# A change to a kernel

A Trainium2 kernel in Tile for eight cores. Each change is traced through the code before it is run; then its result is given, and at the end why.

## The inputs

From the reference program:

~~~python
D_MODEL = 4096
BATCH = 1
SEQ = 256
DEPTH = 1
HEAD_DIM = 128
N_HEADS = D_MODEL // HEAD_DIM
N_HEADS_A = N_HEADS // 2
N_HEADS_B = N_HEADS - N_HEADS_A
D_A = N_HEADS_A * HEAD_DIM
D_B = N_HEADS_B * HEAD_DIM
D_MIX = D_A + D_B
DILATED_PATTERNS = ((128, 1), (512, 4), (2048, 16))
Q_BLOCK = 128
NSA_KV_HEADS = 2
NSA_GROUP = N_HEADS_B // NSA_KV_HEADS
D_KV_B = NSA_KV_HEADS * HEAD_DIM
CMP_BLOCK = 32
CMP_STRIDE = 16
CMP_HIDDEN = 2 * HEAD_DIM
SLC_BLOCK = 64
SLC_TOP = 16
SLC_LOCAL = 2
WIN_B = 512
NORM_EPS = 1e-6
kernel_name = 'hybrid_dilated_nsa_block'
_drawn_inputs = setup_float32
def setup_float32(seed: int = 0) -> dict:
    key = jax.random.key(0)
    ks = jax.random.split(key, 14)
    d_in = sum(_in_widths())
    f = CMP_BLOCK * HEAD_DIM
    nrm = jax.random.normal
    return {
        'x': nrm(ks[0], (BATCH, SEQ, D_MODEL), jnp.float32),
        'norm_g': 1.0 + 0.02 * nrm(ks[1], (DEPTH, D_MODEL), jnp.float32),
        'w_in': nrm(ks[2], (DEPTH, D_MODEL, d_in), jnp.float32) * D_MODEL ** -0.5,
        'cmp_k_pe': 0.1 * nrm(ks[3], (DEPTH, CMP_BLOCK, HEAD_DIM), jnp.float32),
        'cmp_k_w1': nrm(ks[4], (DEPTH, f, CMP_HIDDEN), jnp.float32) * f ** -0.5,
        'cmp_k_w2': nrm(ks[5], (DEPTH, CMP_HIDDEN, HEAD_DIM), jnp.float32) * CMP_HIDDEN ** -0.5,
        'cmp_v_pe': 0.1 * nrm(ks[6], (DEPTH, CMP_BLOCK, HEAD_DIM), jnp.float32),
        'cmp_v_w1': nrm(ks[7], (DEPTH, f, CMP_HIDDEN), jnp.float32) * f ** -0.5,
        'cmp_v_w2': nrm(ks[8], (DEPTH, CMP_HIDDEN, HEAD_DIM), jnp.float32) * CMP_HIDDEN ** -0.5,
        'out_g_a': 1.0 + 0.02 * nrm(ks[9], (DEPTH, D_A), jnp.float32),
        'out_g_b': 1.0 + 0.02 * nrm(ks[10], (DEPTH, D_B), jnp.float32),
        'w_out': nrm(ks[11], (DEPTH, D_MIX, D_MODEL), jnp.float32) * D_MIX ** -0.5,
        'final_g': 1.0 + 0.02 * nrm(ks[12], (D_MODEL,), jnp.float32),
    }
def setup_float32(seed=0):
    import zlib
    import numpy as np
    out = dict(_drawn_inputs(seed))
    spreads = {}
    factors = {'norm_g': 3.205,
     'cmp_k_pe': 8.0,
     'out_g_a': 30.867,
     'out_g_b': 32.096,
     'final_g': 8.297,
     'cmp_v_pe': 5.465}
    for name, (base, spread) in spreads.items():
        noise = np.random.default_rng([zlib.crc32(name.encode()), seed]).standard_normal(out[name].shape)
        drawn = base * np.exp(spread * noise) if base else spread * noise
        out[name] = jnp.asarray(drawn.astype(out[name].dtype))
    for name, factor in factors.items():
        out[name] = (out[name] * factor).astype(out[name].dtype)
    return out
def setup_inputs():
    return {k: jnp.asarray(v).astype(jnp.bfloat16) for k, v in setup_float32(0).items()}
~~~

## The kernel

This version passes the check below.

~~~python
import math
import numpy as np
import concourse.bass as bass
from concourse import mybir
from concourse.libnrt import PhysicalAddress, get_dma_mask_from_physical, logical_to_physical_core_id
F32 = mybir.dt.float32
BF16 = mybir.dt.bfloat16
ALU = mybir.AluOpType
ACT = mybir.ActivationFunctionType
AX = mybir.AxisListType
ET = mybir.EngineType
NEG = -1.0e30
EPS = 1e-6
QA, KA, VA, ZA, QB, KV, ZB, GB = 0, 2048, 4096, 6144, 8192, 10240, 11776, 13824
CORES = ("core_a", "core_b", "hbm")
def input_shard_spec():
    return {
        "x": (None, None, CORES),
        "norm_g": (None, CORES),
        "cmp_k_pe": (None, CORES, None),
        "cmp_k_w1": (None, CORES, None),
        "cmp_v_pe": (None, CORES, None),
        "cmp_v_w1": (None, CORES, None),
        "out_g_a": (None, CORES),
        "out_g_b": (None, CORES),
        "w_out": (None, None, CORES),
        "final_g": (CORES,),
    }
def _slopes():
    sl = (2.0 ** (-8.0 * np.arange(1, 17) / 16)).astype(np.float32).reshape(8, 1, 2)
    return np.ascontiguousarray(np.broadcast_to(sl, (8, 128, 2)))
def kernel(tc, ins, outs):
    nc = tc.nc
    x, w_in, w_out, out = ins["x"], ins["w_in"], ins["w_out"], outs[0]
    sl_np = _slopes()
    sl_d = nc.inline_tensor(sl_np, name="slope_const")
    pe_, dve, act, pool, sp = nc.tensor, nc.vector, nc.scalar, nc.gpsimd, nc.sync
    groups = [list(range(8))]
    with (
        tc.sbuf_pool(name="sb", bufs=1) as sb,
        tc.sbuf_pool(name="wp", bufs=33) as wp,
        tc.sbuf_pool(name="tmp", bufs=3) as tp,
        tc.psum_pool(name="ps", bufs=8) as pp,
        tc.manual_schedule(),
    ):
        def bank(dt=F32):
            t = pp.tile([128, 512 if dt == F32 else 1024], dt, name="bank", tag="bank")
            return t
        xn = sb.tile([128, 2, 512], BF16, name="xn")
        ng = sb.tile([128, 4], BF16, name="ng")
        x_s = [sb.tile([128, 130 if p == 3 else 128], F32, name=f"x_s{p}") for p in range(4)]
        x_all = [sb.tile([128, 8, 130 if p == 3 else 128], F32, name=f"x_all{p}") for p in range(4)]
        idf = sb.tile([128, 128], F32, name="idf")
        idb = sb.tile([128, 128], BF16, name="idb")
        onesb = sb.tile([128, 128], BF16, name="onesb")
        rows = sb.tile([128, 128], BF16, name="rows")
        hg = sb.tile([128, 4, 128], BF16, name="hg")
        pc = sb.tile([128, 4, 128], BF16, name="pc")
        cols = sb.tile([128, 12], F32, name="cols")
        mA = sb.tile([128, 384], F32, name="mA")
        mC = sb.tile([128, 2, 15], F32, name="mC")
        cend = sb.tile([128, 2, 15], F32, name="cend")
        rvis = sb.tile([128, 2], F32, name="rvis")
        slp = sb.tile([128, 2], F32, name="slp")
        jrow = sb.tile([128, 384], F32, name="jrow")
        mB = sb.tile([128, 384], F32, name="mB")
        biasA = sb.tile([128, 2, 384], F32, name="biasA")
        biasB = sb.tile([128, 2, 384], F32, name="biasB")
        biasC = sb.tile([128, 2, 30], F32, name="biasC")
        warm = sb.tile([128, 512], BF16, name="warm")
        rr = sb.tile([128, 2], F32, name="rr")
        mhalf = sb.tile([128, 2], F32, name="mhalf")
        R = sb.tile([128, 256], F32, name="R")
        gates = sb.tile([128, 2, 6], F32, name="gates")
        w1 = sb.tile([128, 2, 4, 256], BF16, name="w1")
        w2 = sb.tile([128, 2, 2, 128], BF16, name="w2")
        gfin = sb.tile([128, 512], BF16, name="gfin")
        kv_s = sb.tile([128, 2, 192], BF16, name="kv_s")
        kv_all = sb.tile([128, 2, 1536], BF16, name="kv_all")
        kvg = sb.tile([128, 2, 4, 128], BF16, name="kvg")
        kwT = sb.tile([128, 2, 256], BF16, name="kwT")
        cT = sb.tile([128, 2, 2, 272], BF16, name="cT")
        rl = sb.tile([128, 2, 4, 30], BF16, name="rl")
        h_s = sb.tile([128, 120], F32, name="h_s")
        h_all = sb.tile([128, 8, 120], F32, name="h_all")
        kcmpT = sb.tile([128, 15], BF16, name="kcmpT")
        vcmp = sb.tile([128, 128], BF16, name="vcmp")
        qbT = sb.tile([128, 2, 256], BF16, name="qbT")
        qaT = sb.tile([128, 2, 256], BF16, name="qaT")
        kaT = sb.tile([128, 2, 256], BF16, name="kaT")
        va = sb.tile([128, 2, 256], BF16, name="va")
        I32 = mybir.dt.int32
        cntA, dist, dmod = biasA[:, 1, :], biasA[:, 0, :].bitcast(I32), biasB[:].bitcast(I32)
        oT = sb.tile([128, 2, 256], F32, name="oT")
        hitA = oT[:].rearrange("p a c -> p (a c)")[:, 0:384]
        y_s = [sb.tile([128, 130], F32, name=f"y_s{i}") for i in range(4)]
        y_all = [sb.tile([128, 8, 130], F32, name=f"y_all{i}") for i in range(4)]
        rab = sb.tile([128, 2, 2], F32, name="rab")
        tmpo = sb.tile([128, 2, 512], F32, name="tmpo")
        u_all = [sb.tile([128, 8, 259], F32, name=f"u_all{i}") for i in range(2)]
        shared = [t[:] for t in x_all] + [kv_all[:], h_all[:]] + [t[:] for t in y_all] + [t[:] for t in u_all]
        with tc.collective(replica_groups=groups, shared_outs=shared, sems=15) as cc:
            dve.memset(warm[:], 0.0)
            dve.memset(rows[:], 0.0)
            pool.memset(idf[:], 1.0)
            pool.affine_select(out=idf[:], in_=idf[:], pattern=[[-1, 128]], compare_op=ALU.is_equal,
                               fill=0.0, base=0, channel_multiplier=1)
            pool.tensor_copy(idb[:], idf[:])
            def after(inst, first, reason):
                tc.add_manual_dep(
                    inst.ins, first.ins.name,
                    mybir.DependencyInfo(mybir.DependencyClass.Sync, mybir.DependencyReason.DATA),
                    reason=reason)
            last = []
            DEPTH = 4
            def dma(out_ap, in_ap, paced=True):
                d = sp.dma_start(out=out_ap, in_=in_ap)
                if paced:
                    if len(last) >= DEPTH:
                        after(d, last[-DEPTH], "pace")
                    last.append(d)
                return d
            def kslice(t, i):
                return t.rearrange("(r q p) c -> q p r c", q=4, p=128)[i // 2, :, 4 * (i % 2):4 * (i % 2) + 4, :]
            def wtile():
                return wp.tile([128, 4, 262], BF16, name="wc", tag="wc")
            def wload(c0, i):
                t = wtile()
                dma(t[:, :, 0:256], kslice(w_in[0, :, bass.ds(c0, 256)], i))
                return t
            apid = act.partition_id()
            sp.dma_start(out=xn[:, :, 0:128], in_=x[0, :, 0:128].rearrange("(t p) c -> p t c", p=128))
            sp.dma_start(out=ng[:], in_=ins["norm_g"][0, :].rearrange("(k p) -> p k", p=128))
            sp.dma_start(out=xn[:, :, 128:512], in_=x[0, :, 128:512].rearrange("(t p) c -> p t c", p=128))
            pid = sp.partition_id()
            vpid = dve.partition_id()
            first = {ET.SP: sp.snap((8 - pid) >> 3)}
            vhalf = nc.s_assert_within(vpid >> 2, 0, 1, skip_runtime_bounds_check_because="core index is below 8")
            p256 = sp.snap(pid * 256)
            p192 = sp.snap(pid * 192 + (KV - 64))
            wA = [[wtile()], [], [], []]
            last.append(act.dma_start(out=wA[0][0][:, :, 0:256],
                                      in_=kslice(w_in[0, :, bass.ds(act.snap(apid * 256 + VA), 256)], 0)))
            qb0 = wtile()
            act.dma_start(out=qb0[:, 0:2, 0:256],
                          in_=kslice(w_in[0, :, bass.ds(act.snap(apid * 256 + QB), 256)], 0)[:, 0:2, :])
            act.dma_start(out=rows[0:2, :], in_=ins["out_g_a"][0, :].rearrange("(k p) -> k p", p=128))
            act.dma_start(out=rows[2:4, :], in_=ins["out_g_b"][0, :].rearrange("(k p) -> k p", p=128))
            act.dma_start(out=rows[4:8, :], in_=ins["cmp_k_pe"][0, :, :])
            act.dma_start(out=rows[8:12, :], in_=ins["cmp_v_pe"][0, :, :])
            wbank = bank()
            def warmup(n):
                for _ in range(n):
                    pe_.matmul(wbank[:], warm[:, 0:128], warm[:], start=True, stop=True)
            warmup(4)
            def xpiece(p):
                tx = bank(BF16)
                for tt in range(2):
                    pe_.transpose(tx[:, tt * 128:(tt + 1) * 128], xn[:, tt, p * 128:(p + 1) * 128], idb[:])
                return dve.tensor_tensor(out=x_s[p][:, 0:128].bitcast(BF16), in0=tx[:, 0:256],
                                         in1=ng[:, p:p + 1].to_broadcast([128, 256]), op=ALU.mult)
            ev0 = xpiece(0)
            warmup(1)
            for p in range(1, 4):
                xpiece(p)
            warmup(3)
            for tt in range(2):
                junk = tp.tile([128, 512], BF16, name="junk", tag="junk")
                act.activation(out=junk[:], in_=xn[:, tt, :], func=ACT.Square,
                               accum_out=x_s[3][:, 128 + tt:129 + tt])
            def bcast(i, dst, src, pat, dep=None):
                inc = cc.remote_dma_broadcast_einops(dst, src, remote_sem=cc.sems[i], repeat=pat)
                if dep is not None:
                    after(cc.last_trigger, dep, "order on the DMA engines")
                cc.wait_inc(cc.sems[i], inc, acquire=[dst])
            for i in range(8):
                for a, c0 in enumerate((p256 + VA, p256 + QB, p256 + KA, p256 + QA)):
                    if i or a > 0:
                        if i == 0 and a == 1:
                            dma(qb0[:, 2:4, 0:256], kslice(w_in[0, :, bass.ds(c0, 256)], 0)[:, 2:4, :])
                            after(last[-1], ev0, "after the first piece")
                            wA[a].append(qb0)
                        else:
                            wA[a].append(wload(c0, i))
                        if i == 4 and a == 1:
                            dma(slp[:], sl_d[bass.ds(pid, 1), :, :].rearrange("o p c -> p (o c)"), False)
            def consts_0():
                pool.memset(onesb[:], 1.0)
                pool.memset(mhalf[:], -0.5)
                pool.memset(hg[:], 0.0)
                pool.memset(pc[:], 0.0)
                pool.iota(jrow[:, 0:128], pattern=[[1, 128]], base=0, channel_multiplier=0,
                          allow_small_or_imprecise_dtypes=True)
                pool.iota(jrow[:, 128:384], pattern=[[1, 256]], base=0, channel_multiplier=0,
                          allow_small_or_imprecise_dtypes=True)
                pool.memset(mB[:], 0.0)
                pool.affine_select(out=mB[:, 0:128], in_=mB[:, 0:128], pattern=[[-1, 128]],
                                   compare_op=ALU.is_ge, fill=NEG, base=0, channel_multiplier=1)
                pool.affine_select(out=mB[:, 128:384], in_=mB[:, 128:384], pattern=[[-1, 256]],
                                   compare_op=ALU.is_ge, fill=NEG, base=128, channel_multiplier=1)
                pool.iota(dist[:, 0:128], pattern=[[-1, 128]], base=1024, channel_multiplier=1)
                pool.iota(dist[:, 128:384], pattern=[[-1, 256]], base=1024 + 128, channel_multiplier=1)
                pool.iota(cend[:], pattern=[[0, 2], [16, 15]], base=31, channel_multiplier=0,
                          allow_small_or_imprecise_dtypes=True)
                pool.memset(mC[:], 0.0)
                pool.affine_select(out=mC[:], in_=mC[:], pattern=[[128, 2], [-16, 15]], compare_op=ALU.is_ge, fill=NEG,
                                   base=-31, channel_multiplier=1)
                pool.memset(rvis[:], 1.0)
                pool.affine_select(out=rvis[:], in_=rvis[:], pattern=[[128, 2]], compare_op=ALU.is_ge, fill=0.0,
                                   base=-31, channel_multiplier=1)
            def xcast(p):
                bcast(p, x_all[p][:], x_s[p][:], "R p c -> S p R c", last_x[(0, 3, 11, 18)[p]] if p else None)
            last_x = list(last)
            xcast(0)
            consts_0()
            seqs = {"kv": [], "zb": [], "za": []}
            g0 = sp.snap(pid * 6 + GB)
            for i in range(8):
                seqs["kv"].append(wload(p192, i))
                dma(seqs["kv"][i][:, :, 256:262], kslice(w_in[0, :, bass.ds(g0, 6)], i), False)
            dma(w2[:, 0], ins["cmp_k_w2"][0].rearrange("(i p) c -> p i c", p=128))
            dma(w1[:, 0], ins["cmp_k_w1"][0].rearrange("(i p) c -> p i c", p=128))
            dma(w1[:, 1], ins["cmp_v_w1"][0].rearrange("(i p) c -> p i c", p=128))
            for nm, off in (("za", ZA), ("zb", ZB)):
                for i in range(8):
                    seqs[nm].append(wload(p256 + off, i))
                    if nm == "za" and i == 3:
                        dma(w2[:, 1], ins["cmp_v_w2"][0].rearrange("(i p) c -> p i c", p=128))
            wo = []
            korder = [(br, h, r) for br in range(2) for h in range(2) for r in range(8)]
            for n in range(16):
                br, h, r = korder[2 * n]
                t = wtile()
                src = w_out[0, br * 2048:(br + 1) * 2048, :].rearrange("(r h p) c -> h p r c", h=2, p=128)
                dma(t[:].rearrange("p a b -> p (a b)")[:, 0:1024].rearrange("p (a b) -> p a b", a=2),
                    src[h, :, r:r + 2, :])
                wo.append(t)
                if n == 3:
                    dma(gfin[:], ins["final_g"][:].partition_broadcast(128))
            def xk(kt, lo=0, n=256):
                return x_all[kt // 8][:, kt % 8, lo // 2:(lo + n) // 2].bitcast(BF16)
            vap, qbp, kap, qap = ([bank(), bank()] for _ in range(4))
            def rms_scale(dst, src, n):
                dve.tensor_scalar(out=dst, in0=src, scalar1=1.0 / n, scalar2=EPS, op0=ALU.mult, op1=ALU.add)
                pool.tensor_tensor(out=dst, in0=dst, in1=mhalf[:, 0:dst.shape[1]], op=ALU.pow)
            diag = sb.tile([128, 2, 2, 128], BF16, name="diag")
            rhl = sb.tile([128, 2, 2], F32, name="rhl")
            rhb = sb.tile([128, 2], BF16, name="rhb")
            SC = 128.0 ** -0.5
            for i in range(8):
                for j in range(4):
                    for tt in range(2):
                        pe_.matmul(vap[tt][:, 0:256], xk(4 * i + j, tt * 128, 128), wA[0][i][:, j, 0:256],
                                   start=(4 * i + j == 0), stop=(4 * i + j == 31))
                if i == 1:
                    dve.tensor_scalar(out=cntA, in0=dist, scalar1=1024.0 + 128.0, scalar2=None, op0=ALU.is_le)
                    for n, m in enumerate((3, 15)):
                        dve.tensor_scalar(out=dmod[:, n, :], in0=dist, scalar1=m, scalar2=None, op0=ALU.bitwise_and)
                        dve.tensor_scalar(out=hitA, in0=dmod[:, n, :], scalar1=0.0, scalar2=None, op0=ALU.is_equal)
                        dve.tensor_tensor(out=cntA, in0=cntA, in1=hitA, op=ALU.add)
                    dve.tensor_scalar(out=mA[:], in0=cntA, scalar1=0.5, scalar2=NEG, op0=ALU.is_lt, op1=ALU.mult)
                    dve.tensor_tensor(out=mA[:], in0=mA[:], in1=mB[:], op=ALU.add)
                    for edge, step in ((1.5, math.log(2.0)), (2.5, math.log(1.5))):
                        dve.tensor_scalar(out=hitA, in0=cntA, scalar1=edge, scalar2=step, op0=ALU.is_gt, op1=ALU.mult)
                        dve.tensor_tensor(out=mA[:], in0=mA[:], in1=hitA, op=ALU.add)
                for a, dst in ((1, qbp), (2, kap), (3, qap)):
                    if i == 7 and a == 3:
                        rp = bank()
                        for tt in range(2):
                            for p in range(2):
                                pe_.matmul(rp[:, tt * 128:(tt + 1) * 128], onesb[:], diag[:, p, tt, :],
                                           start=(p == 0), stop=(p == 1))
                    for j in range(4):
                        for h in range(2):
                            pe_.matmul(dst[h][:, 0:256], wA[a][i][:, j, h * 128:(h + 1) * 128], xk(4 * i + j),
                                       start=(4 * i + j == 0), stop=(4 * i + j == 31))
                    if i == 0 and a == 2:
                        tpc = bank(BF16)
                        pe_.transpose(tpc[:, 0:128], rows[:], idb[:])
                        dve.tensor_copy(cols[:], tpc[:, 0:12])
                        dve.tensor_scalar(out=cols[:, 0:4], in0=cols[:, 0:4], scalar1=0.5, scalar2=None, op0=ALU.mult)
                        for p in range(1, 4):
                            xcast(p)
                            if p == 1:
                                for t in u_all:
                                    pool.memset(t[:], 0.0)
                    if i == 6 and a == 1:
                        dve.tensor_reduce(out=rr[:], in_=x_all[3][:, :, 128:130].rearrange("p r t -> p t r"),
                                          axis=AX.X, op=ALU.add)
                        rms_scale(rr[:], rr[:], 4096.0)
                        dve.tensor_copy(rhb[:], rr[:])
                        dve.tensor_copy(rhl[:, 0, :], rhb[:])
                        dve.tensor_tensor(out=rhl[:, 1, :], in0=rr[:], in1=rhl[:, 0, :], op=ALU.subtract)
                        for p in range(2):
                            for tt in range(2):
                                dve.tensor_scalar(out=diag[:, p, tt, :], in0=idb[:], scalar1=rhl[:, p, tt:tt + 1],
                                                  scalar2=None, op0=ALU.mult)
                        for h in range(2):
                            dve.scalar_tensor_tensor(out=biasB[:, h, :], in0=jrow[:], scalar=slp[:, h:h + 1], in1=mB[:],
                                                     op0=ALU.mult, op1=ALU.add)
                            dve.scalar_tensor_tensor(out=biasA[:, h, :], in0=jrow[:], scalar=slp[:, h:h + 1], in1=mA[:],
                                                     op0=ALU.mult, op1=ALU.add)
                            dve.scalar_tensor_tensor(out=biasC[:, h, :], in0=cend[:].rearrange("p t c -> p (t c)"), scalar=slp[:, h:h + 1],
                                                 in1=mC[:].rearrange("p t c -> p (t c)"), op0=ALU.mult, op1=ALU.add)
                    if i == 7 and a == 1:
                        for tt in range(2):
                            act.activation(out=va[:, tt, :], in_=vap[tt][:, 0:256], func=ACT.Copy, scale=rr[:, tt:tt + 1])
            dve.tensor_copy(R[:], rp[:, 0:256])
            for h in range(2):
                for dst, src, sc in ((qaT, qap, SC), (kaT, kap, 1.0)):
                    dve.scalar_tensor_tensor(out=dst[:, h, :], in0=src[h][:, 0:256], scalar=sc, in1=R[:],
                                             op0=ALU.mult, op1=ALU.mult)
            for h in range(2):
                dve.scalar_tensor_tensor(out=qbT[:, h, :], in0=qbp[h][:, 0:256], scalar=SC, in1=R[:],
                                         op0=ALU.mult, op1=ALU.mult)
            kvp = []
            def kv_k(i):
                for tt in range(2) if i == 0 else ():
                    kvp.append(bank())
                for kt in range(4 * i, 4 * i + 4):
                    for tt in range(2):
                        pe_.matmul(kvp[tt][:, 0:198], xk(kt, tt * 128, 128), seqs["kv"][i][:, kt % 4, 64:262],
                                   start=(kt == 0), stop=(kt == 31))
            def z_k(nm, box, *chunks):
                for i in chunks:
                    for h in range(2) if i == 0 else ():
                        box[h] = bank()
                    for kt in range(4 * i, 4 * i + 4):
                        for h in range(2):
                            pe_.matmul(box[h][:, 0:256], seqs[nm][i][:, kt % 4, h * 128:(h + 1) * 128],
                                       xk(kt), start=(kt == 0), stop=(kt == 31))
            def s_stage(qT, kT):
                ps = bank()
                pe_.matmul(ps[:, 0:128], qT[:, 0:128], kT[:, 0:128], start=True, stop=True)
                pe_.matmul(ps[:, 128:384], qT[:, 128:256], kT, start=True, stop=True)
                return ps
            def m_stage(ps, bias):
                m = tp.tile([128, 8], F32, name="mm", tag="mm", bufs=7)
                e = tp.tile([128, 384], BF16, name="ee", tag="ee", bufs=6)
                for i, (lo, hi) in enumerate(((0, 128), (128, 384))):
                    t = tp.tile([128, 256], F32, name="sc", tag="sc", bufs=4)
                    dve.tensor_tensor_reduce(out=t[:, 0:hi - lo], in0=ps[:, lo:hi], in1=bias[:, lo:hi], scale=-1.0,
                                             scalar=3.0e38, op0=ALU.add, op1=ALU.min, accum_out=m[:, i:i + 1])
                    act.activation(out=e[:, lo:hi], in_=t[:, 0:hi - lo], func=ACT.Exp, bias=m[:, i:i + 1], scale=-1.0,
                                   accum_out=m[:, 2 + i:3 + i])
                return e, m
            def g_stage(em, gate):
                e, m = em
                p = tp.tile([128, 384], BF16, name="pt", tag="pt", bufs=6)
                dve.reciprocal(out=m[:, 4:6], in_=m[:, 2:4])
                for i, (lo, hi) in enumerate(((0, 128), (128, 384))):
                    if gate is None:
                        dve.tensor_scalar(out=p[:, lo:hi], in0=e[:, lo:hi], scalar1=m[:, 4 + i:5 + i], scalar2=None,
                                          op0=ALU.mult)
                    else:
                        dve.tensor_scalar(out=p[:, lo:hi], in0=e[:, lo:hi], scalar1=m[:, 4 + i:5 + i], scalar2=gate(i),
                                          op0=ALU.mult, op1=ALU.mult)
                return p
            def t_stage(p):
                t = bank(BF16)
                for i in range(3):
                    dst = (0, 1, 2)[i]
                    pe_.transpose(t[:, dst * 128:(dst + 1) * 128], p[:, i * 128:(i + 1) * 128], idb[:])
                pT = tp.tile([128, 384], BF16, name="pT", tag="pT", bufs=6)
                act.activation(out=pT[:], in_=t[:, 0:384], func=ACT.Copy)
                return pT
            def pv_stage(po, pT, v0, v1, first, lastp):
                pe_.matmul(po[:, 0:256], v0, pT[:, 0:256], start=first, stop=False, skip_group_check=True)
                pe_.matmul(po[:, 128:256], v1, pT[:, 256:384], start=False, stop=lastp, skip_group_check=True)
            zab, zbb = {}, {}
            gr = sb.tile([128, 2, 6], F32, name="gr")
            def finish_o(idx, po):
                if idx < 2:
                    dve.tensor_copy(oT[:, idx, :], po[:, 0:256])
                sq = tp.tile([128, 256], BF16, name="sq", tag="sq", bufs=2)
                act.activation(out=sq[:], in_=po[:, 0:256], func=ACT.Square)
                return sq
            def ss_stage(idx, sq):
                s = bank()
                for tt in range(2):
                    pe_.matmul(s[:, tt:tt + 1], sq[:, tt * 128:(tt + 1) * 128], onesb[:, 0:1], start=True, stop=True)
                dve.tensor_copy(y_s[idx][:, 128:130], s[:, 0:2])
            def z_act(box, h):
                zs = tp.tile([128, 256], F32, name="zs", tag="zs", bufs=2)
                dve.tensor_tensor(out=zs[:], in0=box[h][:, 0:256], in1=R[:], op=ALU.mult)
                th = tp.tile([128, 256], F32, name="th", tag="th", bufs=2)
                act.activation(out=th[:], in_=zs[:], func=ACT.Tanh, scale=0.5)
                return zs, th
            def z_out(idx, zt, o, eng):
                zs, th = zt
                y, gcol = y_s[idx][:, 0:128].bitcast(BF16), cols[:, idx:idx + 1]
                if eng is dve:
                    dve.scalar_tensor_tensor(out=th[:], in0=th[:], scalar=1.0, in1=zs[:], op0=ALU.add, op1=ALU.mult)
                    dve.scalar_tensor_tensor(out=y, in0=o, scalar=gcol, in1=th[:], op0=ALU.mult, op1=ALU.mult)
                else:
                    eng.tensor_scalar(out=th[:], in0=th[:], scalar1=1.0, scalar2=gcol, op0=ALU.add, op1=ALU.mult)
                    eng.tensor_tensor(out=th[:], in0=th[:], in1=zs[:], op=ALU.mult)
                    eng.tensor_tensor(out=y, in0=th[:], in1=o, op=ALU.mult)
                bcast(6 + idx, y_all[idx][:], y_s[idx][:], "R p c -> S p R c")
            def pv_b(psT, pwT, pcT):
                po = bank()
                pv_stage(po, psT, kvg[:, 0, 1, :], kvg[:, 1, 1, :], True, False)
                pv_stage(po, pwT, kvg[:, 0, 3, :], kvg[:, 1, 3, :], False, False)
                pe_.matmul(po[:, 0:256], vcmp[:], pcT, start=False, stop=True, skip_group_check=True)
                return po
            def c_stage():
                ps = bank()
                for h in range(2):
                    for tt in range(2):
                        pe_.matmul(ps[:, (2 * h + tt) * 15:(2 * h + tt) * 15 + 15], qbT[:, h, tt * 128:(tt + 1) * 128],
                                   kcmpT[:], start=True, stop=True)
                t = sb.tile([128, 4, 15], F32, name="tc")
                mc = sb.tile([128, 3, 4], F32, name="mc")
                ec = sb.tile([128, 4, 15], F32, name="ec")
                dve.tensor_tensor(out=t[:].rearrange("p a c -> p (a c)"), in0=ps[:, 0:60],
                                  in1=biasC[:].rearrange("p h c -> p (h c)"), op=ALU.add)
                dve.tensor_reduce(out=mc[:, 0, :], in_=t[:], axis=AX.X, op=ALU.max)
                dve.tensor_tensor(out=t[:], in0=t[:], in1=mc[:, 0, :].unsqueeze(2).to_broadcast([128, 4, 15]),
                                  op=ALU.subtract)
                act.activation(out=ec[:], in_=t[:], func=ACT.Exp)
                dve.tensor_reduce(out=mc[:, 1, :], in_=ec[:], axis=AX.X, op=ALU.add)
                dve.reciprocal(out=mc[:, 2, :], in_=mc[:, 1, :])
                dve.tensor_tensor(out=mc[:, 2, :].rearrange("p (h t) -> p h t", h=2),
                                  in0=mc[:, 2, :].rearrange("p (h t) -> p h t", h=2),
                                  in1=gates[:].rearrange("p t (h b) -> p h t b", h=2)[:, :, :, 0], op=ALU.mult)
                dve.tensor_tensor(out=pc[:, :, 0:15], in0=ec[:], in1=mc[:, 2, :].unsqueeze(2).to_broadcast([128, 4, 15]),
                                  op=ALU.mult)
                return pc
            def ct_stage(pc):
                t = bank(BF16)
                for i in range(4):
                    pe_.transpose(t[:, i * 128:(i + 1) * 128], pc[:, i, :], idb[:])
                pcT = sb.tile([128, 512], BF16, name="pcT")
                act.activation(out=pcT[:], in_=t[:, 0:512], func=ACT.Copy)
                return pcT
            gate = lambda h, b: (lambda tt: gates[:, tt, h * 3 + b:h * 3 + b + 1])
            kv_k(0)
            kv_k(1)
            sa0 = s_stage(qaT[:, 0, :], kaT[:, 0, :])
            ea0 = m_stage(sa0, biasA[:, 0])
            kv_k(2)
            kv_k(3)
            sa1 = s_stage(qaT[:, 1, :], kaT[:, 1, :])
            ea1 = m_stage(sa1, biasA[:, 1])
            pa0 = g_stage(ea0, None)
            for i in range(4, 8):
                kv_k(i)
            pa1 = g_stage(ea1, None)
            for tt in range(2):
                act.activation(out=kv_s[:, tt, :], in_=kvp[tt][:, 0:192], func=ACT.Copy, scale=rr[:, tt:tt + 1])
                dve.tensor_scalar(out=gr[:, tt, :], in0=kvp[tt][:, 192:198], scalar1=rr[:, tt:tt + 1],
                                  scalar2=None, op0=ALU.mult)
            bcast(4, kv_all[:].rearrange("p a (r c) -> p a r c", r=8), kv_s[:], "R p a c -> S p a R c")
            act.activation(out=gates[:], in_=gr[:], func=ACT.Tanh, scale=0.5)
            dve.tensor_scalar(out=gates[:], in0=gates[:], scalar1=0.5, scalar2=0.5, op0=ALU.mult, op1=ALU.add)
            g0v = gates[:].rearrange("p t (h b) -> p t h b", h=2)[:, :, :, 0]
            dve.tensor_tensor(out=g0v, in0=g0v, in1=rvis[:].unsqueeze(2).to_broadcast([128, 2, 2]), op=ALU.mult)
            z_k("za", zab, 0)
            pa0T = t_stage(pa0)
            pa1T = t_stage(pa1)
            z_k("za", zab, 1)
            po = bank()
            pv_stage(po, pa0T, va[:, 0, 0:128], va[:, 1, 0:128], True, True)
            sqa0 = finish_o(0, po)
            z_k("za", zab, 2)
            po = bank()
            pv_stage(po, pa1T, va[:, 0, 128:256], va[:, 1, 128:256], True, True)
            sqa1 = finish_o(1, po)
            z_k("za", zab, 3)
            vgrp = dve.snap(vhalf * 128)
            kvv = kv_all[:].rearrange("p t (i c) -> p t i c", c=256)
            for tt in range(2):
                dve.tensor_copy(kvg[:, tt], kvv[:, tt, 2:6, bass.ds(vgrp, 128)])
            tk2 = bank(BF16)
            for a, c in ((0, 0), (1, 2)):
                for tt in range(2):
                    pe_.transpose(tk2[:, a * 256 + tt * 128:a * 256 + (tt + 1) * 128], kvg[:, tt, c, :], idb[:])
            act.activation(out=kwT[:].rearrange("p a t -> p (a t)"), in_=tk2[:, 0:512], func=ACT.Copy)
            tkv = [bank(BF16), bank(BF16)]
            for kvi in range(2):
                for g in range(2):
                    for tt in range(2):
                        c0 = kvi * 256 + g * 128
                        pe_.transpose(tkv[kvi][:, g * 256 + tt * 128:g * 256 + (tt + 1) * 128],
                                      kv_all[:, tt, c0:c0 + 128], idb[:])
            dve.tensor_copy(cT[:, 0, :, 0:256], tkv[0][:, 0:512].rearrange("p (g t) -> p g t", g=2))
            act.activation(out=cT[:, 1, :, 0:256], in_=tkv[1][:, 0:512].rearrange("p (g t) -> p g t", g=2), func=ACT.Copy)
            vl = dve.snap(vpid * 4)
            for kvi in range(2):
                dve.tensor_tensor(out=rl[:, kvi].rearrange("p i (g c) -> p g i c", g=2),
                                  in0=cT[:, kvi, :, bass.ds(vl, 240)].rearrange("p g (c s) -> p g s c", s=16)[:, :, 0:4, :],
                                  in1=cols[:, 4 + kvi * 4:8 + kvi * 4].unsqueeze(1).unsqueeze(3).to_broadcast([128, 2, 4, 15]),
                                  op=ALU.add)
            z_k("za", zab, 4)
            ss0 = s_stage(qbT[:, 0, :], kwT[:, 0, :])
            es0 = m_stage(ss0, biasB[:, 0])
            hp = bank()
            for kvi in range(2):
                for half in range(2):
                    o0 = (kvi * 2 + half) * 30
                    for i in range(4):
                        pe_.matmul(hp[:, o0:o0 + 30], w1[:, kvi, i, half * 128:(half + 1) * 128], rl[:, kvi, i, :],
                                   start=(i == 0), stop=(i == 3))
            dve.tensor_copy(h_s[:], hp[:, 0:120])
            bcast(5, h_all[:], h_s[:], "R p c -> S p R c")
            ss_stage(0, sqa0)
            ss_stage(1, sqa1)
            sw0 = s_stage(qbT[:, 0, :], kwT[:, 1, :])
            ew0 = m_stage(sw0, biasB[:, 0])
            z_k("za", zab, 5)
            ss1 = s_stage(qbT[:, 1, :], kwT[:, 0, :])
            es1 = m_stage(ss1, biasB[:, 1])
            sw1 = s_stage(qbT[:, 1, :], kwT[:, 1, :])
            ew1 = m_stage(sw1, biasB[:, 1])
            z_k("za", zab, 6, 7)
            hh = sb.tile([128, 4, 15], F32, name="hh")
            vg15 = dve.snap(vhalf * 15)
            dve.tensor_reduce(out=hh[:], in_=h_all[:].rearrange("p r (a c) -> p a c r", a=4)[:, :, bass.ds(vg15, 15), :],
                              axis=AX.X, op=ALU.add)
            h2 = sb.tile([128, 4, 15], F32, name="h2")
            dve.tensor_tensor(out=h2[:], in0=hh[:], in1=hh[:], op=ALU.mult)
            dve.tensor_scalar(out=h2[:], in0=h2[:], scalar1=0.044715, scalar2=1.0, op0=ALU.mult, op1=ALU.add)
            dve.tensor_tensor(out=h2[:], in0=h2[:], in1=hh[:], op=ALU.mult)
            act.activation(out=h2[:], in_=h2[:], func=ACT.Tanh, scale=0.7978845608028654)
            ps0 = g_stage(es0, gate(0, 1))
            dve.scalar_tensor_tensor(out=hg[:, :, 0:15], in0=h2[:], scalar=1.0, in1=hh[:], op0=ALU.add, op1=ALU.mult)
            pw0 = g_stage(ew0, gate(0, 2))
            zt0 = z_act(zab, 0)
            zt1 = z_act(zab, 1)
            z_out(0, zt0, oT[:, 0, :], pool)
            z_out(1, zt1, oT[:, 1, :], pool)
            z_k("zb", zbb, 0)
            z_k("zb", zbb, 1)
            cp = bank()
            for half in range(2):
                pe_.matmul(cp[:, 0:15], w2[:, 0, half, :], hg[:, half, 0:15], start=(half == 0), stop=(half == 1))
            for half in range(2):
                pe_.matmul(cp[:, 128:256], hg[:, 2 + half, :], w2[:, 1, half, :], start=(half == 0), stop=(half == 1))
            dve.tensor_scalar(out=kcmpT[:], in0=cp[:, 0:15], scalar1=0.5, scalar2=None, op0=ALU.mult)
            dve.tensor_scalar(out=vcmp[:], in0=cp[:, 128:256], scalar1=0.5, scalar2=None, op0=ALU.mult)
            ps1 = g_stage(es1, gate(1, 1))
            pw1 = g_stage(ew1, gate(1, 2))
            ps0T = t_stage(ps0)
            pw0T = t_stage(pw0)
            z_k("zb", zbb, 2)
            pc = c_stage()
            z_k("zb", zbb, 3)
            ps1T = t_stage(ps1)
            pw1T = t_stage(pw1)
            z_k("zb", zbb, 4)
            z_k("zb", zbb, 5)
            pcT = ct_stage(pc)
            z_k("zb", zbb, 6)
            pb0 = pv_b(ps0T, pw0T, pcT[:, 0:256])
            sqb0 = finish_o(2, pb0)
            pb1 = pv_b(ps1T, pw1T, pcT[:, 256:512])
            sqb1 = finish_o(3, pb1)
            z_k("zb", zbb, 7)
            ss_stage(2, sqb0)
            ss_stage(3, sqb1)
            zt2 = z_act(zbb, 0)
            zt3 = z_act(zbb, 1)
            z_out(2, zt2, pb0[:, 0:256], dve)
            z_out(3, zt3, pb1[:, 0:256], dve)
            def branch_scale(br):
                s4 = tp.tile([128, 2, 2], F32, name="s4", tag="s4", bufs=2)
                for h in range(2):
                    v = y_all[br * 2 + h][:, :, 128:130]
                    dve.tensor_reduce(out=s4[:, h, :], in_=v.rearrange("p r t -> p t r"), axis=AX.X, op=ALU.add)
                dve.tensor_tensor(out=rab[:, br, :], in0=s4[:, 0, :], in1=s4[:, 1, :], op=ALU.add)
                rms_scale(rab[:, br, :], rab[:, br, :], 2048.0)
            def oproj(br, outs_, hs=(0, 1)):
                for h in hs:
                    for r in range(8):
                        n = (br * 2 + h) * 8 + r
                        wt = wo[n // 2][:].rearrange("p a b -> p (a b)")[:, (n % 2) * 512:(n % 2) * 512 + 512]
                        for tt, dst, lo, hi in outs_:
                            pe_.matmul(dst[:, 0:hi - lo], y_all[br * 2 + h][:, r, tt * 64:(tt + 1) * 64].bitcast(BF16),
                                       wt[:, lo:hi], start=(h == 0 and r == 0), stop=(h == 1 and r == 7))
            cuts = ((0, 0, 256), (0, 256, 512), (1, 160, 384), (1, 0, 160), (1, 384, 512))
            sent = (slice(1, 130), slice(130, 259), slice(82, 194), slice(0, 82), slice(194, 259))
            ssc = (1, 258, 0, 1, 258)
            def span(i):
                return (*cuts[i], sent[i], ssc[i])
            def to_rank0(items):
                for arm in tc.SwitchCoreId([ET.Pool]):
                    rank = arm.logical % 8
                    root = PhysicalAddress.from_phys(
                        logical_to_physical_core_id(arm.logical - rank, arm.node_id_4), node_id=arm.node_id_4)
                    for i in items if rank else ():
                        tt, lo, hi, sl, c = span(i)
                        cc.remote_dma(u_all[tt][:, rank, sl], u_all[tt][:, 0, sl], remote_sem=cc.sems[10 + i], pid=root.pnc,
                                      routing_id=root.rid,
                                      dma_engine_mask=get_dma_mask_from_physical(arm.pa.phys, root.phys))
                    if rank == 0:
                        for i in items:
                            tt, lo, hi, sl, c = span(i)
                            inc = 0
                            for k in range(1, 8):
                                peer = logical_to_physical_core_id(arm.logical + k, arm.node_id_4)
                                inc += bin(get_dma_mask_from_physical(peer, root.phys)).count("1")
                            cc.wait_inc(cc.sems[10 + i], inc, acquire=[u_all[tt][:, 1:, sl]])
            us = {}
            def mix(i):
                tt, lo, hi, sl, c = span(i)
                n = hi - lo
                u = us[i] = tp.tile([128, 512], F32, name="u", tag="u", bufs=2)
                dve.scalar_tensor_tensor(out=u[:, 0:n], in0=accb[i][:, 0:n], scalar=rab[:, 1, tt:tt + 1],
                                         in1=tmpo[:, tt, lo:hi], op0=ALU.mult, op1=ALU.add)
            def square(i):
                tt, lo, hi, sl, c = span(i)
                n = hi - lo
                junk = tp.tile([128, 512], BF16, name="junk", tag="junk")
                act.activation(out=junk[:, 0:n], in_=us[i][:, 0:n], func=ACT.Square, accum_out=u_all[tt][:, 0, c:c + 1])
            def gain(i, eng=dve):
                tt, lo, hi, sl, c = span(i)
                eng.tensor_tensor(out=u_all[tt][:, 0, 2 + lo // 2:2 + hi // 2].bitcast(BF16), in0=us[i][:, 0:hi - lo],
                                  in1=gfin[:, lo:hi], op=ALU.mult)
            def tail1(i):
                mix(i)
                square(i)
                gain(i)
            epst = sb.tile([128, 1], F32, name="epst")
            rt = sb.tile([128, 2, 4], F32, name="rt")
            def ss_sum(dst, tt, c, n):
                dve.tensor_reduce(out=dst, in_=u_all[tt][:, :, c:c + n], axis=AX.XY, op=ALU.add)
            def pre(tt):
                ss_sum(rt[:, tt, 0:1], tt, 0, 2)
                dve.tensor_scalar(out=rt[:, tt, 0:1], in0=rt[:, tt, 0:1], scalar1=1.0 / 4096.0, scalar2=EPS,
                                  op0=ALU.mult, op1=ALU.add)
            def root(tt):
                ss_sum(rt[:, tt, 1:2], tt, 258, 1)
                act.activation(out=rt[:, tt, 2:3], in_=rt[:, tt, 1:2], func=ACT.Sqrt, scale=1.0 / 4096.0,
                               bias=rt[:, tt, 0:1])
            def recip(tt):
                dve.reciprocal(out=rt[:, tt, 3:4], in_=rt[:, tt, 2:3])
            def put(tt, r0, n=2, on_act=False):
                v = u_all[tt][:, r0:r0 + n, 2:258].bitcast(BF16)
                if on_act:
                    act.activation(out=v, in_=v, func=ACT.Copy, scale=rt[:, tt, 3:4])
                else:
                    dve.tensor_scalar(out=v, in0=v, scalar1=rt[:, tt, 3:4], scalar2=None, op0=ALU.mult)
                stores.append((out[0, tt * 128:(tt + 1) * 128, :].rearrange("p (r c) -> p r c", r=8)[:, r0:r0 + n, :], v))
            stores = []
            acca = [bank(), bank()]
            accb = [bank() for _ in range(5)]
            def part(i, hs=(0, 1)):
                tt, lo, hi = cuts[i]
                oproj(1, ((tt, accb[i], lo, hi),), hs)
            def plus_x(tt):
                dve.scalar_tensor_tensor(out=tmpo[:, tt, :], in0=acca[tt][:], scalar=rab[:, 0, tt:tt + 1],
                                         in1=xn[:, tt, :], op0=ALU.mult, op1=ALU.add)
            oproj(0, ((0, acca[0], 0, 512), (1, acca[1], 0, 512)))
            branch_scale(0)
            plus_x(0)
            dve.memset(epst[:], EPS)
            act.activation(out=rt[:, 0, 0:1], in_=epst[:], func=ACT.Sqrt)
            branch_scale(1)
            plus_x(1)
            part(0, (0,))
            part(1, (0,))
            part(0, (1,))
            tail1(0)
            part(1, (1,))
            tail1(1)
            to_rank0((0, 1))
            pre(0)
            part(2)
            mix(2)
            square(2)
            gain(2, pool)
            part(3)
            mix(3)
            root(0)
            square(3)
            gain(3)
            recip(0)
            put(0, 7, 1)
            put(0, 6, 1, on_act=True)
            part(4)
            tail1(4)
            to_rank0((2, 3, 4))
            put(0, 4)
            put(0, 2, on_act=True)
            put(0, 0)
            pre(1)
            root(1)
            recip(1)
            put(1, 7, 1)
            put(1, 5, 2)
            put(1, 3, on_act=True)
            put(1, 0, 3)
            for arm in tc.Switch(first, 2):
                if arm == 1:
                    for dst, src in stores:
                        sp.dma_start(out=dst, in_=src)
~~~

## The check

Each version is built for the chip and then run in the instruction-level simulator with its race detector on. The run must end, and the outputs must be finite and agree with the reference within bounds. A version can fail by a data race, a semaphore race, a deadlock, NaN or inf, wrong values, a read of memory that it has not written, or a refusal by the build. The simulator fills memory that was never written with NaN and refuses most reads of bytes that still belong to an earlier tile. Tile gives a tile its slot at its first write; tiles of one tag take their slots in the order in which the code first writes them, while other ready work may be reordered; a deadlock over slots is found when the kernel is built.

## Change 1, to the kernel above

~~~diff
--- before.py
+++ after.py
@@ -74,7 +74,11 @@
         gates = sb.tile([128, 2, 6], F32, name="gates")
         w1 = sb.tile([128, 2, 4, 256], BF16, name="w1")
         w2 = sb.tile([128, 2, 2, 128], BF16, name="w2")
+        gfr = sb.tile([128, 512], BF16, name="gfr")
         gfin = sb.tile([128, 512], BF16, name="gfin")
+        gin = sb.tile([128, 4, 48], BF16, name="gin")
+        g_s = sb.tile([128, 8, 12], F32, name="g_s")
+        g_all = sb.tile([128, 8, 12], F32, name="g_all")
         kv_s = sb.tile([128, 2, 192], BF16, name="kv_s")
         kv_all = sb.tile([128, 2, 1536], BF16, name="kv_all")
         kvg = sb.tile([128, 2, 4, 128], BF16, name="kvg")
@@ -98,8 +102,8 @@
         rab = sb.tile([128, 2, 2], F32, name="rab")
         tmpo = sb.tile([128, 2, 512], F32, name="tmpo")
         u_all = [sb.tile([128, 8, 259], F32, name=f"u_all{i}") for i in range(2)]
-        shared = [t[:] for t in x_all] + [kv_all[:], h_all[:]] + [t[:] for t in y_all] + [t[:] for t in u_all]
-        with tc.collective(replica_groups=groups, shared_outs=shared, sems=15) as cc:
+        shared = [t[:] for t in x_all] + [kv_all[:], h_all[:], g_all[:]] + [t[:] for t in y_all] + [t[:] for t in u_all]
+        with tc.collective(replica_groups=groups, shared_outs=shared, sems=16) as cc:
             dve.memset(warm[:], 0.0)
             dve.memset(rows[:], 0.0)
             pool.memset(idf[:], 1.0)
@@ -136,6 +140,7 @@
             vpid = dve.partition_id()
             first = {ET.SP: sp.snap((8 - pid) >> 3)}
             vhalf = nc.s_assert_within(vpid >> 2, 0, 1, skip_runtime_bounds_check_because="core index is below 8")
+            p512 = sp.snap(pid * 512)
             p256 = sp.snap(pid * 256)
             p192 = sp.snap(pid * 192 + (KV - 64))
             wA = [[wtile()], [], [], []]
@@ -184,6 +189,8 @@
                             wA[a].append(wload(c0, i))
                         if i == 4 and a == 1:
                             dma(slp[:], sl_d[bass.ds(pid, 1), :, :].rearrange("o p c -> p (o c)"), False)
+                        if i == 1 and a == 0:
+                            dma(gin[:], w_in[0, bass.ds(p512, 512), GB:GB + 48].rearrange("(q p) c -> p q c", p=128), False)
             def consts_0():
                 pool.memset(onesb[:], 1.0)
                 pool.memset(mhalf[:], -0.5)
@@ -214,18 +221,16 @@
             xcast(0)
             consts_0()
             seqs = {"kv": [], "zb": [], "za": []}
-            g0 = sp.snap(pid * 6 + GB)
             for i in range(8):
                 seqs["kv"].append(wload(p192, i))
-                dma(seqs["kv"][i][:, :, 256:262], kslice(w_in[0, :, bass.ds(g0, 6)], i), False)
-            dma(w2[:, 0], ins["cmp_k_w2"][0].rearrange("(i p) c -> p i c", p=128))
+            dma(w2[:, 0], ins["cmp_k_w2"][0].rearrange("(p i) c -> p i c", i=2))
             dma(w1[:, 0], ins["cmp_k_w1"][0].rearrange("(i p) c -> p i c", p=128))
             dma(w1[:, 1], ins["cmp_v_w1"][0].rearrange("(i p) c -> p i c", p=128))
             for nm, off in (("za", ZA), ("zb", ZB)):
                 for i in range(8):
                     seqs[nm].append(wload(p256 + off, i))
                     if nm == "za" and i == 3:
-                        dma(w2[:, 1], ins["cmp_v_w2"][0].rearrange("(i p) c -> p i c", p=128))
+                        dma(w2[:, 1], ins["cmp_v_w2"][0].rearrange("(p i) c -> p i c", i=2))
             wo = []
             korder = [(br, h, r) for br in range(2) for h in range(2) for r in range(8)]
             for n in range(16):
@@ -236,7 +241,8 @@
                     src[h, :, r:r + 2, :])
                 wo.append(t)
                 if n == 3:
-                    dma(gfin[:], ins["final_g"][:].partition_broadcast(128))
+                    dma(gfr[0:128:32, :], ins["final_g"][:].partition_broadcast(4))
+                    dve.stream_shuffle(gfin[:], gfr[:], [0] * 32)
             def xk(kt, lo=0, n=256):
                 return x_all[kt // 8][:, kt % 8, lo // 2:(lo + n) // 2].bitcast(BF16)
             vap, qbp, kap, qap = ([bank(), bank()] for _ in range(4))
@@ -266,6 +272,7 @@
                 for a, dst in ((1, qbp), (2, kap), (3, qap)):
                     if i == 7 and a == 3:
                         rp = bank()
+                        pe_.matmul(rp[:, 256:268], rows[:], idb[:, 0:12], start=True, stop=True)
                         for tt in range(2):
                             for p in range(2):
                                 pe_.matmul(rp[:, tt * 128:(tt + 1) * 128], onesb[:], diag[:, p, tt, :],
@@ -275,15 +282,19 @@
                             pe_.matmul(dst[h][:, 0:256], wA[a][i][:, j, h * 128:(h + 1) * 128], xk(4 * i + j),
                                        start=(4 * i + j == 0), stop=(4 * i + j == 31))
                     if i == 0 and a == 2:
-                        tpc = bank(BF16)
-                        pe_.transpose(tpc[:, 0:128], rows[:], idb[:])
-                        dve.tensor_copy(cols[:], tpc[:, 0:12])
-                        dve.tensor_scalar(out=cols[:, 0:4], in0=cols[:, 0:4], scalar1=0.5, scalar2=None, op0=ALU.mult)
                         for p in range(1, 4):
                             xcast(p)
                             if p == 1:
                                 for t in u_all:
                                     pool.memset(t[:], 0.0)
+                        act.activation(out=g_s[:].bitcast(BF16).rearrange("p s (q c) -> p s q c", q=4),
+                                       in_=gin[:].rearrange("p q (s c) -> p s q c", s=8), func=ACT.Copy)
+                        inc = cc.remote_dma_broadcast_einops(g_all[:], g_s[:], remote_sem=cc.sems[15],
+                                                             rearrange="R p S f -> S p R f")
+                        cc.wait_inc(cc.sems[15], inc, acquire=[g_all[:]])
+                        for n in range(8):
+                            pool.tensor_copy(seqs["kv"][n][:, :, 256:262],
+                                             g_all[:, 4 * (n % 2):4 * (n % 2) + 4, 3 * (n // 2):3 * (n // 2) + 3].bitcast(BF16))
                     if i == 6 and a == 1:
                         dve.tensor_reduce(out=rr[:], in_=x_all[3][:, :, 128:130].rearrange("p r t -> p t r"),
                                           axis=AX.X, op=ALU.add)
@@ -313,6 +324,8 @@
             for h in range(2):
                 dve.scalar_tensor_tensor(out=qbT[:, h, :], in0=qbp[h][:, 0:256], scalar=SC, in1=R[:],
                                          op0=ALU.mult, op1=ALU.mult)
+            dve.tensor_scalar(out=cols[:, 0:4], in0=rp[:, 256:260], scalar1=0.5, scalar2=None, op0=ALU.mult)
+            dve.tensor_copy(cols[:, 4:12], rp[:, 260:268])
             kvp = []
             def kv_k(i):
                 for tt in range(2) if i == 0 else ():
@@ -499,7 +512,7 @@
                 for half in range(2):
                     o0 = (kvi * 2 + half) * 30
                     for i in range(4):
-                        pe_.matmul(hp[:, o0:o0 + 30], w1[:, kvi, i, half * 128:(half + 1) * 128], rl[:, kvi, i, :],
+                        pe_.matmul(hp[:, o0:o0 + 30], w1[:, kvi, i, half::2], rl[:, kvi, i, :],
                                    start=(i == 0), stop=(i == 3))
             dve.tensor_copy(h_s[:], hp[:, 0:120])
             bcast(5, h_all[:], h_s[:], "R p c -> S p R c")
~~~

### Trace

1. The diff, hunk by hunk.
 - New SBUF tiles: `gfr` 1024 B, `gin` 384 B, `g_s` 384 B and `g_all` 384 B per partition.
 - `g_all` joins `shared`; `sems` goes from 15 to 16.
 - `p512` is snapped on SP; `g0` goes.
 - `gin` is loaded on SP at i=1, a=0, unpaced.
 - The eight small DMAs into `seqs["kv"][i][:, :, 256:262]` go.
 - `w2` is loaded as `(p i)`, and `w1` is read with `half::2`.
 - `gfin` now comes from four rows of `gfr` through `dve.stream_shuffle`.
 - The `tpc` transpose goes; a matmul into `rp[:, 256:268]` replaces it, and `cols` is written after `qbT`.
 - At i=0, a=2, ACT packs `g_s`, a remote exchange on `sems[15]` fills `g_all`, and Pool copies it into the kv tiles.

2. Space, in bytes per partition, each tile rounded up to 32.
 - The `sb` tiles up to `u_all` come to 106560. With `diag`, `rhl`, `rhb`, `gr`, the tiles of `c_stage`, `pcT`, `hh`, `h2`, `epst` and `rt` they come to 109888.
 - `wp` is 33 x 2112 = 69696.
 - `tmp` is junk 3072, mm 224, ee 4608, sc 4096, pt 4608, pT 4608, sq 1024, zs 2048, th 2048, s4 64, u 4096, in all 30496.
 - The old total is 210080. The new tiles add 2176, giving 212256.
 - The Trainium skill (SBUF) gives about 208 KiB usable, 212992. It fits with 736 bytes left, unless the builder keeps some more for itself.

3. Are the gate weights the same numbers? Core R loads rows 512R + 128q + p into `gin[p, q, 0:48]`. `g_s` as bf16 is `[p, s, q, c]` with 24 = 4 x 6 elements, so slice s holds columns 6s to 6s+5. Under `"R p S f -> S p R f"` core S receives `g_all[p, R, f]`, with bf16 index 6q + c. The old `kslice(.., n)` put row 512r + 128q + p with q = n//2 and r = 4(n%2)+j at `[p, j]`. The new read `g_all[:, 4*(n % 2):..., 3*(n // 2):...]` gives R = 4(n%2)+j and bf16 6q to 6q+5. For n=0: R 0-3, f 0-2. For n=3: R 4-7, f 3-5. For n=7: R 4-7, f 9-11, the last of 12. They agree.

4. Order around the exchange. `gin` is written by SP, read by ACT into `g_s`, and sent after that; Tile sees these accesses. Sems 0-9 serve `bcast` and 10-14 serve `to_rank0`, so 15 has a single user. `cc.wait_inc(..., acquire=[g_all[:]])` precedes the Pool copies. `g_all` is written once and has no earlier contents to protect. PE reads columns 64:262 of the kv tiles in `kv_k`, after the i loop, so it is ordered after both the DMA and the Pool copy.

5. Can Pool block for ever on the kv tiles? The `wc` tag has 33 slots. The wA tiles are numbers 0-31 with number 4i+a, kv[0] is 32 and kv[7] is 39, which needs number 6 (i=1, a=2) released. PE reaches that with `x_all[0]` alone, whose broadcast comes before in Pool's order; broadcasts 1-3 and the `u_all` memsets also precede the copies. Pool's next duty is the `pow` at i=6. No cycle.

6. `dve.stream_shuffle` stands in DVE's program order before the masks of i=1 and the `rr` work of i=6. Can it wait on work that waits on it? `gfr` follows wo[3] on SP. That tile is number 32+24+3 = 59 and needs number 26, which is i=6, a=2. So DVE may stall until PE ends that group. Does PE up to there need a later DVE result?
 - Banks in order of first write: `wbank`, four `tx`, then vap, qbp, kap and qap, two each. These eight take the eight slots as the first five are freed by earlier PE and DVE work.
 - The old `tpc` would have been a ninth tile between kap and qap, freed only by a DVE copy queued behind the shuffle; that copy is gone.
 - `rp` at i=7, a=3 takes a `vap` bank freed by ACT, which needs `rr`. That lies after the shuffle, which is satisfied at i=6, a=2.
 - `x_s` and the square sums come from earlier DVE and ACT work. The broadcasts of pieces 1-3 are on no later DVE result.
 The chain runs PE i=6, SP, DVE shuffle, `rr`, `diag`, PE i=7. It stalls DVE but does not close.

7. The shuffle's data. `gfr[0:128:32, :]` writes partitions 0, 32, 64 and 96 only; the other 124 hold NaN. The mask `[0] * 32` takes partition 0 of each 32-group, so every output partition gets a written row, and no arithmetic mixes in the others. The operand `gfr[:]` does name unwritten partitions. Would the simulator object to the operand rather than to the selected lanes? The printed lines do not decide that; NaN fill by itself does not reach `gfin`. The destination's step of 32 rows is in dim 0 of a DMA, and the Trainium skill (DMA) faults only later dims that step partitions.

8. `rp[:, 256:268]` with `start=True` gives out[m, n] = rows[n, m], an exact bf16 value, the same as the transpose. The later `start=True` groups at columns 0:256 clear written bits over the bank; the Trainium skill (PSUM) says that data stays. Nothing accumulates onto 256:268 afterwards. 268 columns fit a bank of 512. The zeros of `rows` in partitions 12-127 come from the memset.

9. `cols` readers: `rl` on DVE after bcast 4, `z_out` on Pool and DVE. All follow the new writes in program order. DVE reads `rp` in fp32, one PSUM input each. Nothing read `cols` between the old place and the new one.

10. Hidden order. `w1[:, kvi, i, half::2]` gives 128 columns, and partition m of half holds hidden 2m+half. `w2[p, i]` is now row 2p+i. `hg[:, half]` against `w2[:, 0, half]` pairs hidden 2m+half with row 2m+half, and the value side `hg[:, 2+half]` with `w2[:, 1, half]` does the same. Both loads changed together, so the sums agree.

11. Operand legality. The ACT packing has 128 partitions and three free dims (8, 4, 6) in SBUF. The Pool copies touch SBUF only. Slices of 3 fp32 bitcast to 6 bf16 match `256:262`, 4 x 6 on both sides.

12. Weighing. No fault followed from a printed line. The riskiest access is the shuffle's read of `gfr`, closed for values by `[0] * 32` over `gfr[0:128:32, :]`; next comes the 736-byte margin. The removal of `tpc` closes the cycle that the early shuffle would otherwise risk. The forecast is a pass, with the residual risk in a refusal or an unwritten-read report at the shuffle.

Verdict before the run: it passes the check (chance of passing: 73 in 100).

### Result

The version read memory that it had not written, or went out of bounds.

~~~text
concourse.bass_interp.WorkerFailure: Worker process crashed during simulation: 1 (exit code 1), 2 (exit code 1), 3 (exit code 1), 4 (exit code 1), 5 (exit code 1), 7 (exit code 1), 8 (exit code 1)
Worker 1 raised RuntimeError: Attempt to read data for sbuf tensor gfr_142 (id: 40) accessed memory that's partially uninitialized
(The other workers' errors are in this exception's `raised`, and on stderr.)
~~~

## Trying a fix

The message names the sbuf tensor `gfr_142` (id: 40) and calls the memory read partially uninitialized. The DMA into `gfr[0:128:32, :]` writes partitions 0, 32, 64 and 96; the other 124 of `gfr` are never written. The only reader, `dve.stream_shuffle(gfin[:], gfr[:], [0] * 32)`, takes all 128 as its input. Its mask selects only written rows, but the report concerns the operand. Step 7 raised exactly this and left it open. The change set it off by adding this pair of lines in place of the full 128-partition load of `gfin`. One repair is to give all of `gfr` defined bytes before the DMA lays the four rows over them. A memset beside that of `rows` does so and keeps the four-row load. `gin`, `g_s` and `g_all` are written in full.

~~~diff
--- before.py
+++ after.py
@@ -107,4 +107,5 @@
             dve.memset(warm[:], 0.0)
             dve.memset(rows[:], 0.0)
+            dve.memset(gfr[:], 0.0)
             pool.memset(idf[:], 1.0)
             pool.affine_select(out=idf[:], in_=idf[:], pattern=[[-1, 128]], compare_op=ALU.is_equal,
~~~

All 128 partitions of `gfr` are then written before the shuffle, and Tile orders the DMA after the memset because both write `gfr`. The zeros are never selected, so `gfin` holds the same values. The memset stands before anything DVE waits for, so it adds no cycle, and it takes no space or semaphore. What remains is a fault later in the run that this read hid, in the shuffle's result, the new exchange or `w1` and `w2`. Chance of passing: 88 in 100.

The patched version passed the check.

The run confirms that writing all of `gfr` before the shuffle ends the report, and that no second fault was hidden behind it; the patched version was not run on a chip. The memset only quiets the check: by the mask, `gfin` gets the same rows as before. The change is kept whole; the DMA into `gfr` now also waits for the memset. A `pool.memset` in `consts_0`, before that DMA, is another place for it, not tried here.

## Why change 1 failed

The rule, which comes from the message, is that for a masked shuffle the simulator goes by the bytes that the read operand names, whatever lanes the mask then picks. Before the change the DMA wrote all 128 partitions of `gfin`, so its readers in `gain` met no unwritten row. By the mask as written, stale bytes elsewhere in `gfr` would not reach `gfin`; on the printed lines only the checker objects.

The trace in hindsight. Step 7 reached the place and let it go. It noted that "The operand `gfr[:]` does name unwritten partitions", then closed with "The printed lines do not decide that". That the operand counts and not the selected lanes is settled only by the message. But the check names "a read of memory that it has not written" as a failure of its own, and no line says that a mask narrows what counts as read, so the open question should have weighed against a pass.

Step 12 named "an unwritten-read report at the shuffle" as a residual risk, which is what came, but still forecast a pass; its "closed for values" answers NaN spread and not the read itself.

In step 5, the statement that kv[7], tile 39, needs number 6 released holds: 33 slots, 39 - 33 = 6. In step 6, 59 - 33 = 26 also holds. The stall of DVE behind the early shuffle was rightly described as not closing a cycle: the patched version keeps the shuffle in that place and passes. It also bears out step 2 in that the tiles fit, since the memset adds no tile; it does not measure the 736 bytes.

To carry over. When a load is narrowed to some partitions and a later masked shuffle spreads them, compare the partitions written with the whole input operand, not with the lanes that the mask selects; for such a shuffle the simulator counts every byte the operand names.
